# A change to a kernel

A Trainium2 kernel in raw Bass. Each change is traced through the code before it is run; then its result is given, and at the end why.

## The inputs

From the reference program:

~~~python
D_MODEL = 1024
BATCH = 1
SEQ = 256
DEPTH = 2
EPS = 1e-6
ROPE_THETA = 10000.0
D_FF = 2816
GDN_HEADS = 4
GDN_DK = 128
GDN_DV = 128
GDN_CONV = 4
GDN_CHUNK = 64
RET_HEADS = 4
RET_DK = 64
RET_DV = 128
RET_CHUNK = 64
DIL_HEADS = 4
DIL_DH = 128
DIL_PATTERNS = ((128, 1), (512, 4), (2048, 16))
DIFF_HEADS = 4
DIFF_DK = 64
DIFF_DV = 128
Q_BLOCK = 128
GDN_QK_W = GDN_HEADS * GDN_DK
GDN_V_W = GDN_HEADS * GDN_DV
GDN_CONV_W = 2 * GDN_QK_W + GDN_V_W
RET_QK_W = RET_HEADS * RET_DK
RET_V_W = RET_HEADS * RET_DV
IN0_SPLITS = (GDN_CONV_W, GDN_V_W, GDN_HEADS, GDN_HEADS, RET_QK_W, RET_QK_W, RET_V_W, RET_V_W)
IN0_W = sum(IN0_SPLITS)
MIX0_W = GDN_V_W + RET_V_W
DIL_W = DIL_HEADS * DIL_DH
DIFF_QK_W = DIFF_HEADS * 2 * DIFF_DK
DIFF_V_W = DIFF_HEADS * DIFF_DV
IN1_SPLITS = (DIL_W, DIL_W, DIL_W, DIFF_QK_W, DIFF_QK_W, DIFF_V_W)
IN1_W = sum(IN1_SPLITS)
MIX1_W = DIL_W + DIFF_V_W
N_EVEN = (DEPTH + 1) // 2
N_ODD = DEPTH // 2
MIX_WIDTH = 1024
A_GROUPS = 4
CHUNK = 128
def setup_inputs(seed=0):
    out = dict(first_inputs(seed))
    for name, value in second_inputs(seed + 1).items():
        if name != "x":
            out[name + "_2"] = value
    return out
def setup_inputs(seed=0):
    import zlib
    import numpy as np
    out = dict(_drawn_inputs(seed))
    spreads = {}
    factors = {'l1_lambda_k1': 8.271,
     'l1_lambda_k2': 7.46,
     'sgu_ln_b_2': 3.824,
     'rwkv_w2_2': 3.825,
     'nsa_cmp_pos_k_2': 8.0,
     'moe_router_b_2': 4.307,
     'l0_ffn2_norm': 2.779,
     'l1_ffn2_norm': 2.936,
     'rwkv_k_k_2': 2.763,
     'rwkv_gn_b_2': 3.156,
     'nsa_cmp_pos_v_2': 2.91,
     'l1_ffn1_norm': 4.294,
     'l1_mix_norm': 3.362,
     'l1_diff_norm': 3.317}
    for name, (base, spread) in spreads.items():
        noise = np.random.default_rng([zlib.crc32(name.encode()), seed]).standard_normal(out[name].shape)
        drawn = base * np.exp(spread * noise) if base else spread * noise
        out[name] = jnp.asarray(drawn.astype(out[name].dtype))
    for name, factor in factors.items():
        out[name] = (out[name] * factor).astype(out[name].dtype)
    return out
~~~

## The kernel

This version passes the check below. Parts that the changes do not touch are left out, as marked.

~~~python
import math
from contextlib import ExitStack
import numpy as np
import concourse.bass as bass
from concourse import mybir
F32 = mybir.dt.float32
F32R = mybir.dt.float32r
BF16 = mybir.dt.bfloat16
ACT = mybir.ActivationFunctionType
ALU = mybir.AluOpType
AX = mybir.AxisListType
P = 128
SEQ, D_MODEL, D_FF = 256, 1024, 2816
TT = SEQ // P
KT = D_MODEL // P
EXPERTS, D_EXPERT = 8, 1408
EPS = 1e-6
STEP = 3 * D_MODEL
COLS = STEP // KT
SLOTS = 3
PART = STEP // 3
TURN = 6
# ... lines 23 to 25 left out
CMP_N, CMP_PAD = 15, 16
# ... lines 27 to 30 left out
DELTA_T, DELTA_K = 4, 6
ATT_K = 8
RWKV_K, RWKV_T = 3, 5
SPARSE_K, SPARSE_T, SPARSE_C = 3, 6, 3
# ... lines 35 to 39 left out
        self.at, self.width = {}, 0
# ... lines 41 to 59 left out
    def __call__(self, label=None):
# ... lines 61 to 72 left out
def network_kernel(nc, x_in, stream, columns_in, rows_in, tables_in, gains_in, out, marks):
    ctx = ExitStack()
    with ctx:
        def sb(name, shape):
            return ctx.enter_context(nc.sbuf_tensor(name, shape, F32))
        def sem(name):
            return ctx.enter_context(nc.semaphore(name))
        ring = sb("ring", [P, SLOTS, STEP])
        X = sb("X", [P, TT, D_MODEL])
        hT_hi, hT_lo = (ctx.enter_context(nc.sbuf_tensor(n, [P, KT, SEQ], F32R)) for n in ("hT_hi", "hT_lo"))
        O = sb("O", [P, TT, D_MODEL])
# ... lines 84 to 92 left out
        warm, warm_exp, warm_silu = (sb(n, [P, 1]) for n in ("warm", "warm_exp", "warm_silu"))
        psum = ctx.enter_context(nc.psum_tensor("psum", [P, 8, 512], F32))
        class Arena:
# ... lines 96 to 100 left out
            def __call__(self, name, shape, dtype=F32):
                self.taken += 4 * math.prod(shape[1:])
                return self.own.enter_context(nc.sbuf_tensor(name, shape, dtype))
# ... lines 104 to 119 left out
        def table(name):
            return tables[:, TABLE[name]]
        def wide(ap, n):
            return ap.unsqueeze(len(ap.shape)).to_broadcast(list(ap.shape) + [n])
        def over(ap, n):
            return ap.unsqueeze(1).to_broadcast([ap.shape[0], n, ap.shape[1]])
        ident, ones = table("ident"), table("ones")
# ... lines 127 to 130 left out
        hi_last_ready = sem("hi_last_ready")
        lo_ready = sem("lo_ready")
        lo_last_ready = sem("lo_last_ready")
# ... lines 134 to 152 left out
        rwkv, sparse, moe, proj, inverse = (stages[n] for n in ("rwkv", "sparse", "moe", "proj", "inverse"))
        def after(label):
            name, n = marks.get(label, ("norm_tensor", 1))
            return progress[name].sem, n
        bank_of, bank_order = {}, []
        def open_bank(pe, label):
            n = len(bank_order)
            bank_of[label] = n % 8
            bank_order.append(label)
            if n >= 8 and bank_order[n - 8] is not None:
                pe.wait_ge(*after(f"used {bank_order[n - 8]}"))
            return psum[:, n % 8, :]
# ... lines 165 to 173 left out
        def bank(label):
            return psum[:, bank_of[label], :]
        first_step, total = [], 0
        for kind, _ in NETWORK:
# ... lines 178 to 184 left out
        def split_hi(act, g, gv, parts=range(3), freed=None):
# ... lines 186 to 201 left out
        def split_lo_last(pool, g, gv):
            k = in_ring(g, g)[0]
            pool.wait_ge(hi_last_ready, gv + 1)
            pool.tensor_tensor(part(w_lo, g, 2), ring[:, k, 2 * PART:STEP], part(w_hi, g, 2).bitcast(F32), ALU.subtract) \
                .then_inc(lo_last_ready, 1)
# ... lines 207 to 209 left out
        def three_passes(pe, out_, w, x, first, last):
            pe.matmul(out_, w[0], x[0], start=first, stop=False, skip_group_check=True)
            pe.matmul(out_, w[0], x[1], start=False, stop=False, skip_group_check=True)
            return pe.matmul(out_, w[1], x[0], start=False, stop=last, skip_group_check=True)
# ... lines 214 to 217 left out
        def keep_warm(pe, bank_, n):
            for _ in range(n):
                pe.matmul(bank_.rearrange("p (o c) -> p o c", o=2), idle_w, idle_x, start=True, stop=True, skip_group_check=True)
# ... lines 221 to 238 left out
        def norm_vector(dve, n):
# ... lines 240 to 243 left out
            for t, q in places(KT, range(TT)):
                dve.wait_ge(*after(f"norm {n} hi {t} {q}"))
                src = bank(f"norm {n} turn {t} {q}")
# ... lines 247 to 251 left out
        def norm_turned_scalar(act, n):
            for t, q in places(KT, range(TT)):
                act.wait_ge(*after(f"norm {n} turn {t} {q}"))
                src = bank(f"norm {n} turn {t} {q}")
# ... lines 256 to 267 left out
        def head_tensor(pe, n, pairs=PAIRS):
# ... lines 269 to 277 left out
        def head_scalar(act, n, pairs=PAIRS):
# ... lines 279 to 284 left out
        def head_vector(dve, n, pairs=PAIRS):
            hi, lo = operand(n)
            for p in pairs:
                dve.wait_ge(*after(f"norm {n} hi {p}"))
                for i in range(2):
                    k = 2 * p + i
                    dve.scalar_tensor_tensor(lo[:, k, :], head_bank(n, p)[:, i * SEQ:(i + 1) * SEQ], gain_of(n)[:, k:k + 1], hi[:, k, :].bitcast(F32),
                                             ALU.mult, ALU.subtract).then_inc(*norm.vector(f"norm {n} hT {k}"))
# ... lines 293 to 303 left out
        def stats_vector(dve, n, factor=None):
# ... lines 305 to 307 left out
            for t in range(TT):
                dve.tensor_scalar(rstd_diag[:, t, :], ident, rstd[:, t:t + 1], None, ALU.mult).then_inc(*norm.vector(f"norm {n} diag"))
# ... lines 310 to 320 left out
        def turn_tensor(pe, name, stage, tiles, sources, ts=range(TT), warm=(0, 0)):
            for t in ts:
                for q in range(0, tiles, 4):
                    b = open_bank(pe, f"{name} turn {t} {q}")
                    if q == 0:
                        keep_warm(pe, b, warm[t])
                        pe.wait_ge(*after(sources[t]))
                    for k in range(4):
                        last = pe.transpose(b[:, k * P:(k + 1) * P], O[:, t, (q + k) * P:(q + k + 1) * P], ident)
                    last.then_inc(*stage.tensor(f"{name} turn {t} {q}"))
        def turned(t, q):
            return (slice(None), slice(q, q + 4), slice(t * P, (t + 1) * P)), four(O[:, t, q * P:(q + 4) * P])
        def places(tiles, ts):
            return [(t, q) for t in ts for q in range(0, tiles, 4)]
        def turn_vector(dve, name, stage, tiles, ts=range(TT)):
            for t, q in places(tiles, ts):
                dve.wait_ge(*after(f"{name} hi {t} {q}"))
                at, _ = turned(t, q)
                dve.tensor_tensor(hT_lo[at], four(bank(f"{name} turn {t} {q}")), hT_hi[at].bitcast(F32), ALU.subtract) \
                   .then_inc(*stage.vector(f"{name} hT {t} {q}"))
                marks[f"used {name} turn {t} {q}"] = marks[f"{name} hT {t} {q}"]
        def turn_scalar(act, name, stage, tiles, ts=range(TT)):
            for t, q in places(tiles, ts):
                act.wait_ge(*after(f"{name} turn {t} {q}"))
                act.activation(hT_hi[turned(t, q)[0]], four(bank(f"{name} turn {t} {q}")), ACT.Copy).then_inc(*stage.scalar(f"{name} hi {t} {q}"))
# ... lines 346 to 351 left out
        def release(pe, name, s):
            pe.wait_ge(*after(f"{name} {s} last"))
            pe.nop().then_inc(early_used, 1)
            pe.nop().then_inc(steps_used, 1)
        K_COLS = {"delta": 2056, "attn": ATT_K * COLS, "rwkv": 1024, "sparse": 1048}
        def width(name, s):
            i = s - {"delta": DELTA_T, "rwkv": RWKV_T}.get(name, 0)
# ... lines 359 to 375 stand in the diff
                    elif s == 0 and k % 4 == 0 and k < tiles and (kind in "ka" or j == 0):
                        wait_hT(pe, source, j if kind in "ka" else TT - 1, k)
# ... lines 378 to 387 stand in the diff
                    release(pe, name, s - 1)
                if (s, j) == (0, 0) and after_first is not None:
                    after_first()
                if (s, j) in after_tile:
                    after_tile[s, j]()
                if isinstance(source, int) and "t" in kinds and s == 0 and j == len([x for x in proj_tiles(kinds) if x[0] == 0]) - 1:
# ... lines 394 to 398 left out
        def proj_copies_scalar(act, name, at, kinds, place, between={}, ahead=False, later={}):
            g0 = first_step[at]
            act.wait_ge(*after(f"norm {at} rstd"))
            for n, (s, kind, j) in enumerate(proj_tiles(kinds)):
# ... lines 403 to 408 left out
                if owner(n, kind) == 0:
                    act.wait_ge(*after(f"{name} {s} {j}"))
                    (dst, src), = place(s, j, bank(f"{name} {s} {j}"))
                    act.activation(dst, src, ACT.Copy, scale=rstd[:, j:j + 1]).then_inc(*proj.scalar(f"used {name} {s} {j}"))
        def proj_copies_vector(dve, name, at, kinds, place, between={}, ahead=False, later={}, lasts=(), row_at=None, scale_of=None):
            g0, row_kept = first_step[at], False
            for n, (s, kind, j) in enumerate(proj_tiles(kinds)):
# ... lines 416 to 421 left out
                if s in lasts and j == 0 and s + 1 < len(kinds) + ahead:
                    dve.wait_ge(lo_last_ready, g0 + s + 1)
# ... lines 424 to 448 left out
        def proj_pool(pool, g0, n, lasts=()):
            for g in range(g0 + 1, g0 + n):
                if g - g0 - 1 in lasts:
                    continue
                if g - g0 - 2 in lasts:
                    pool.wait_ge(lo_last_ready, g)
                split_lo_last(pool, g, g)
        def wait_proj(eng, name, kinds, steps=range(99)):
            tiles = [(owner(n, kind), s, j) for n, (s, kind, j) in enumerate(proj_tiles(kinds)) if s in steps]
# ... lines 458 to 464 stand in the diff
            heads = {(1, 0): lambda: head_tensor(pe, at + 1, (0,)), (2, 0): lambda: head_tensor(pe, at + 1, (1, 2))}
            routes = {(1, 0): lambda: route_turn_tensor(pe, at + 1, 0), (1, 1): lambda: router_tensor(pe, range(0, 2), True),
                      (2, 0): lambda: [route_turn_tensor(pe, at + 1, p) for p in (1, 2)]}
            proj_tensor(pe, f"{name} out", g0, "k" * OUT_STEPS, name, tiles, after_first=after_first, warm=warm,
                        after_tile=heads if into_ffn else routes, keep_last=into_ffn, begun=begun)
        def out_scalar(act, at, name, done, stage, tiles=KT, meanwhile=None, ahead=False, turned=None):
# ... lines 471 to 497 left out
        def out_pool(pool, at, first=0):
# ... lines 499 to 504 left out
        def out_vector(dve, name, at, ahead=1):
# ... lines 506 to 509 left out
            for s, kind, j in proj_tiles("k" * OUT_STEPS):
                if j == 0 and ahead <= s + 1 and g0 + s + 1 < moe_first:
                    split_lo(dve, g0 + s + 1, g0 + s + 1)
                c0, c1 = s * COLS, min((s + 1) * COLS, D_MODEL)
# ... lines 514 to 532 left out
        def out_turn_vector(dve, name, at, stage, tiles=KT, meanwhile=None):
# ... lines 534 to 545 left out
        for kind, _ in NETWORK:
            ffn_steps_before.append(n_ff)
            n_ff += STEPS[kind] if kind in ("ffn", "moe") else 0
        def ffn_loop(eng, n, step):
            turns = (n - 2) // TURN
# ... lines 551 to 737 left out
        def inverse_tensor(pe, name, T, U, Y, AM, warm=0, meanwhile=None, at_level={}):
# ... lines 739 to 819 left out
        def delta_tensor(pe, at):
# ... lines 821 to 912 left out
            out_tensor(pe, "delta", at,
                       after_first=lambda: turn_tensor(pe, "delta", delta, KT, gated, range(TT - 1, TT), warm=(0, 3)), warm=10)
        def delta_scalar(act, at):
            def does(label, *args, **kw):
                act.activation(*args, **kw).then_inc(*delta.scalar(label))
# ... lines 918 to 937 left out
            between = {s + 2: lambda s=s: activate(s) for s in range(DELTA_T)}
# ... lines 939 to 980 left out
        def delta_vector(dve, at):
            def does(label, op, *args, wait=None):
                op(*args).then_inc(*delta.vector(label))
# ... lines 984 to 1031 left out
            between = {s + 1: lambda s=s: convolve(s) for s in range(DELTA_T)}
# ... lines 1033 to 1075 left out
            dve.wait_ge(*after("delta ks"))
# ... lines 1077 to 1092 left out
        UNIT = 3 * P
# ... lines 1094 to 1106 left out
        ident_bf16 = ident.bitcast(BF16).rearrange("p (c two) -> p c two", two=2)[:, :, 1]
        bias_bf16 = table("bias").bitcast(BF16).rearrange("p (b c two) -> p b c two", c=P, two=2)[:, :, :, 1]
        def masked_max_vector(dve, stage, name, units, scale, small):
            for i, u in enumerate(units):
                dve.wait_ge(*after(f"{u}"))
                dve.tensor_reduce(small[:, i, :], bank(u)[:, 0:UNIT].rearrange("p (b c) -> p b c", c=P), AX.X, ALU.max).then_inc(*stage.vector())
# ... lines 1113 to 1129 left out
                marks[f"{name} exp {u}"] = marks[f"{name} exp"]
        def softmax_tail_vector(dve, stage, name, S, small):
            dve.wait_ge(*after(f"{name} exp"))
            dve.tensor_copy(small[:, :, 2], small[:, :, 1]).then_inc(*stage.vector())
# ... lines 1134 to 1147 stand in the diff
            pe.wait_ge(*after(source))
            for j in range(3):
                ins = pe.transpose(b[:, j * P:(j + 1) * P], s[:, j * P:(j + 1) * P], ident)
            ins.then_inc(*stage.tensor(label))
        def unit_blocks(s, t):
            return [s[:, 0:P]] if t == 0 else [s[:, P:2 * P], s[:, 2 * P:UNIT]]
# ... lines 1154 to 1165 left out
        DILATED, DIFF = 0, 1
        Q_COLS, V_COLS = {DIFF: 0, DILATED: 1024}, {DIFF: 2048, DILATED: 2560}
# ... lines 1168 to 1171 left out
        def attention_tensor(pe, at):
            g0 = first_step[at]
            def turn_groups(side):
                for t in range(TT):
                    for qk in range(2):
# ... lines 1177 to 1182 left out
                        ins.then_inc(*attn.tensor(f"attn turned {t} {i}"))
            def scores(i):
                if i < 2:
                    for t in range(TT):
                        for qk in range(2):
                            pe.wait_ge(*after(f"used attn turned {t} {2 * min(i, 1) + qk}"))
# ... lines 1189 to 1195 left out
            def mixed(side, t):
                b = bank(f"attn o {side} {t}") if (side, t) == (DIFF, 0) else open_bank(pe, f"attn o {side} {t}")
                for u in A_SIDES[side]:
                    pe.wait_ge(*after(f"used attn pt {u}"))
# ... lines 1200 to 1212 left out
            proj_tensor(pe, "attn", g0, A_KINDS, at,
                        between={3: lambda: turn_groups(DIFF), 4: lambda: scores(1), 5: lambda: scores(2), 6: lambda: turn_groups(DILATED)},
                        after_tile={(7, 0): lambda: scores(0)})
# ... lines 1216 to 1228 left out
        def attention_scalar(act, at):
            def does(label, *args, **kw):
                act.activation(*args, **kw).then_inc(*attn.scalar(label))
# ... lines 1232 to 1241 left out
            def exps(i):
                softmax_scalar(act, attn, f"attn {i}", *(x[:, 4 * i:4 * i + 4, :] for x in (a_S, a_max, a_sum)))
# ... lines 1244 to 1249 left out
            proj_copies_scalar(act, "attn", at, A_KINDS, a_place, {0: lam, 6: lambda: (by_channel(DILATED), exps(2))},
                               later={4: lambda: by_channel(DIFF), 6: lambda: exps(1)}, ahead=True)
# ... lines 1252 to 1269 left out
        def attention_vector(dve, at):
            def does(label, op, *args):
                op(*args).then_inc(*attn.vector(label))
# ... lines 1273 to 1279 left out
            def rotate(i):
                side, qk = divmod(i, 2)
                c0, dim = Q_COLS[side] + 512 * qk, (128, 64)[side]
                half = dim // 2
                wait_proj(dve, "attn", A_KINDS, range(c0 // COLS, (c0 + 511) // COLS + 1))
                for t in range(TT):
                    rope_vector(dve, attn, a_tok[:, t, c0:c0 + 512].rearrange("p (h d) -> p h d", d=dim), half,
                                table(f"cos{half}")[:, half * t:half * t + half], table(f"sin{half}")[:, half * t:half * t + half],
                                a_rope.rearrange("p (i h c) -> p i h c", i=4, c=half))
                    marks[f"attn rope {t} {i}"] = (attn.vector.name, attn.vector.n)
# ... lines 1290 to 1294 left out
            def scores(i):
                softmax_head_vector(dve, attn, f"attn {i}", a_S[:, 4 * i:4 * i + 4, :], A_GROUPS[i], (128 if i == 0 else 64) ** -0.5,
                                    table("bias_dil" if i == 0 else "bias"), a_max[:, 4 * i:4 * i + 4, :])
# ... lines 1298 to 1325 left out
            proj_copies_vector(dve, "attn", at, A_KINDS, a_place,
                               {5: lambda: rotate(1), 6: lambda: (combine(1), combine(2), scores(0))},
                               later={2: lambda: rotate(2), 3: lambda: (rotate(3), lam()), 4: lambda: rotate(0), 5: lambda: scores(1), 6: lambda: scores(2)}, lasts=range(ATT_K))
            for u in A_SIDES[DIFF]:
                dve.wait_ge(*after(f"attn pt {u}"))
# ... lines 1331 to 1347 left out
        SLOTS8 = 8
        with Arena() as take:
            out_parity = (first_step[[n for n, (kind, _) in enumerate(NETWORK) if kind == "sparse"][0]] + SPARSE_K + SPARSE_T + SPARSE_C) % 2
            n_half = []
# ... lines 1352 to 1358 left out
            n_qn = take("n_qn", [P, 4, SEQ])
            n_tok = take("n_tok", [P, TT, SPARSE_K * COLS])
# ... lines 1361 to 1363 left out
            n_qr = take("n_qr", [P, 4, SEQ])
            n_kt = take("n_kt", [P, 2, SEQ])
            n_zb_hi, n_zb_lo = ([take(f"n_zb_{n}{i}", [P, 16 + 3, 2, CMP_PAD], F32R) for i in range(2)] for n in ("hi", "lo"))
            n_hid = [take(f"n_hid{i}", [P, 2, 2 * CMP_PAD]) for i in range(2)]
            n_hv = take("n_hv", [P, 2, 4, 2 * CMP_PAD])
# ... lines 1369 to 1375 stand in the diff
        n_rope = O_flat[:, 1536:1792].rearrange("p (i h c) -> p i h c", i=4, c=8)
        n_row2 = O_flat[:, 1792:2048]
        n_rows = n_rows_[0:2 * CMP_PAD]
# ... lines 1379 to 1386 stand in the diff
            return n_S0 if i == 0 else n_group(i)
        N_KINDS = "k" * SPARSE_K + "t" * (SPARSE_T - 1) + "u"
        KS, VS, KW, VW, GL = 512, 640, 768, 896, 1024
# ... lines 1390 to 1410 left out
        def slot_rows(s):
            return slice(64 * (s % 2), 64 * (s % 2) + 64)
        def sparse_tensor(pe, at):
            g0 = first_step[at]
            def turn_plain():
# ... lines 1416 to 1423 left out
            def turn_rotated():
                for t in range(TT):
                    pe.wait_ge(*after(f"sparse rope {t}"))
                    b = open_bank(pe, f"sparse qr {t}")
                    for i in range(4):
                        ins = pe.transpose(b[:, i * P:(i + 1) * P], n_tok[:, t, i * P:(i + 1) * P], ident)
                    ins.then_inc(*sparse.tensor(f"sparse qr {t}"))
                    b = open_bank(pe, f"sparse kt {t}")
# ... lines 1432 to 1460 stand in the diff
                w = [x[:, g % 2, :].rearrange("p (q c) -> p q c", q=12) for x in (w_hi, w_lo)]
                for block_ in range(12 * s, min(12 * s + 12, 32)):
                    which, l = divmod(block_, 16)
                    if l == 0:
                        b = open_bank(pe, f"sparse hid {which}")
                        pe.wait_ge(*after(f"sparse zb {which}"))
                    windows = [x[which].rearrange("p l h n -> p (l h n)")[:, 2 * CMP_PAD * l:2 * CMP_PAD * l + P] for x in (n_zb_hi, n_zb_lo)]
                    ins = three_passes(pe, b[:, 0:2 * P], windows, [x[:, block_ % 12, :] for x in w], l == 0, l == 15)
                    if l == 15 or block_ % 12 == 11:
                        ins.then_inc(*sparse.tensor(f"sparse hid {which}" if l == 15 else f"sparse c {s} last"))
# ... lines 1471 to 1486 stand in the diff
                                    n_hid[0][:, i, kv * CMP_PAD:(kv + 1) * CMP_PAD], start=i == 0, stop=i == 1)
            ins.then_inc(*sparse.tensor("sparse kcmp"))
            pe.wait_ge(*after("sparse hv"))
            b = open_bank(pe, "sparse vcmp")
            for i in range(2):
# ... lines 1492 to 1536 stand in the diff
            def plain():
                for t in range(TT):
                    act.wait_ge(*after(f"sparse qn {t}"))
                    does(f"used sparse qn {t}", n_qn[:, :, t * P:(t + 1) * P], four(bank(f"sparse qn {t}")), ACT.Copy)
            def gate():
                wait_proj(act, "sparse", N_KINDS, range(SPARSE_K))
                does("sparse gate", n_gate.rearrange("p t b s -> p t (b s)"), n_tok[:, :, GL:GL + 24], ACT.Sigmoid)
                act.activation(warm[:, :], eps, ACT.Exp)
            def rotated():
                for t in range(TT):
                    act.wait_ge(*after(f"sparse qr {t}"))
                    does(f"used sparse qr {t}", n_qr[:, :, t * P:(t + 1) * P], four(bank(f"sparse qr {t}")), ACT.Copy)
                    act.wait_ge(*after(f"sparse kt {t}"))
# ... lines 1550 to 1571 stand in the diff
            act.activation(warm[:, :], eps, ACT.Exp)
            for which in range(2):
# ... lines 1574 to 1600 stand in the diff
        def sparse_vector(dve, at):
            def does(label, op, *args):
                op(*args).then_inc(*sparse.vector(label))
            def settle():
                dve.wait_ge(*sparse.vector.so_far())
            does(None, dve.memset, n_pad[:, :, 0:2], 0.0)
# ... lines 1607 to 1612 stand in the diff
                for c0, heads in ((0, 8), (KS, 2), (KW, 2)):
                    rope_vector(dve, sparse, n_tok[:, t, c0:c0 + 64 * heads].rearrange("p (h d) -> p h d", d=64), 8,
                                table("cos8")[:, 8 * t:8 * t + 8], table("sin8")[:, 8 * t:8 * t + 8], n_rope[:, :, 0:heads, :])
                marks[f"sparse rope {t}"] = (sparse.vector.name, sparse.vector.n)
            def windows():
                wait_proj(dve, "sparse", N_KINDS, range(SPARSE_K, SPARSE_K + 2))
# ... lines 1619 to 1633 left out
            def squared_row():
                does(None, dve.tensor_tensor, n_row2, rstd_row[:, :], rstd_row[:, :], ALU.mult)
                settle()
# ... lines 1637 to 1643 left out
            def largest(i):
                masked_max_vector(dve, sparse, f"sparse {i}", N_GROUPS[i], 64 ** -0.5, n_max[:, 4 * i:4 * i + 4, :])
            def weights(i):
                S, r = n_exps(i), n_sum[:, 4 * i:4 * i + 4, :]
                softmax_tail_vector(dve, sparse, f"sparse {i}", S, r)
                for b in range(3):
                    gate = n_gate[:, 0 if b == 0 else 1, 1 + i // 2, 4 * (i % 2):4 * (i % 2) + 4]
                    does(None, dve.tensor_tensor, r[:, :, b], r[:, :, b], gate, ALU.mult)
# ... lines 1652 to 1685 stand in the diff
            settle()
            does("sparse c less max", dve.tensor_tensor, sc, sc, wide(n_cs[:, 0, :], CMP_PAD), ALU.subtract)
# ... lines 1688 to 1695 stand in the diff
            settle()
            does(None, dve.tensor_reduce, n_cs[:, 1, :], sc, AX.X, ALU.add)
            settle()
# ... lines 1699 to 1703 left out
            does(None, dve.tensor_tensor, by_token, by_token, n_gate[:, :, 0, :], ALU.mult)
            settle()
            does("sparse pc", dve.tensor_tensor, sc, sc, wide(n_cs[:, 1, :], CMP_PAD), ALU.mult)
# ... lines 1707 to 1713 stand in the diff
            r_flat = {}
            def eights(*names):
                for name in names:
# ... lines 1717 to 1753 left out
        def r_place(s, j, b):
            if s < RWKV_T:
                return [(r_pb[:, 3 * s + j, 1:1 + SEQ], b[:, 0:SEQ])]
            c0 = (s - RWKV_T) * COLS
# ... lines 1758 to 1760 left out
        def rwkv_tensor(pe, at):
            g0 = first_step[at]
            def lora():
                w2 = col("lora")
                for name, rows_, label in (("w", slice(0, 64), "rwkv tanh"), ("a", slice(64, P), "rwkv mixed 0")):
                    for i in range(2):
                        b = open_bank(pe, f"rwkv {name} {i}")
                        if i == 0:
                            pe.wait_ge(*after(label))
# ... lines 1770 to 1914 left out
            def does(label, *args, **kw):
                act.activation(*args, **kw).then_inc(*rwkv.scalar(label))
# ... lines 1917 to 1937 left out
            def exps():
                act.wait_ge(*after("rwkv exponents"))
                act.wait_ge(*after("rwkv kn"))
                does(None, r_f[:, :], r_f[:, :], ACT.Exp, scale=NEG_ROOT_E)
                does("rwkv e2", r_e2[:, :, :], r_c[:, :, :], ACT.Exp, scale=-NEG_ROOT_E)
                does("rwkv e1p", r_ld[:, :, :], r_ld[:, :, :], ACT.Exp, scale=NEG_ROOT_E)
                act.wait_ge(*after("rwkv e2"))
                does("rwkv exp", r_c[:, :, :], r_c[:, :, :], ACT.Exp, scale=NEG_ROOT_E)
# ... lines 1946 to 2039 left out
            def does(label, op, *args):
                op(*args).then_inc(*rwkv.vector(label))
# ... lines 2042 to 2243 left out
        def route_turn_tensor(pe, n, p, ts=range(TT)):
# ... lines 2245 to 2251 left out
        def router_tensor(pe, ks, first=False):
# ... lines 2253 to 2260 left out
        def route_copy_scalar(act, p, ts=range(TT)):
# ... lines 2262 to 2577 left out
            def does(label, op, *args):
                op(*args).then_inc(*moe.vector(label))
# ... lines 2580 to 2716 left out
                  "sparse": {"tensor": sparse_tensor, "scalar": sparse_scalar, "vector": sparse_vector, "pool": sparse_pool}}
# ... lines 2718 to 2862 left out
    at = 0
# ... lines 2864 to 2983 left out
    for _ in range(2):
# ... lines 2985 to 2990 left out
~~~

## The check

Each version is built for the chip and then run in the instruction-level simulator with its race detector on. The run must end, and the outputs must be finite and agree with the reference within bounds. A version can fail by a data race, a semaphore race, a deadlock, NaN or inf, wrong values, a read of memory that it has not written, or a refusal by the build. The simulator fills memory that was never written with NaN and refuses most reads of bytes that still belong to an earlier tile. The race detector takes semaphore waits and drains, with what follows from them, as order. Queue order serves between TensorE's matmuls and transposes, except in the row-tile case below; on another engine it does not order a compute instruction's write after an earlier compute instruction's read, whatever the distance. It also counts as data races, when nothing orders them, two engines on one PSUM bank and 32-partition quadrant, reads included; two matmuls from different row tiles of one tiling mode into one bank and quadrant; and two Pool instructions in which different Q7 cores both read or both write the same 16 partitions, the cores being counted from each operand's start partition. A wait on an engine's compute instruction covers its earlier compute instructions. Most reads of SBUF or PSUM bytes last written under another tensor's name are refused, padding included.

## Change 1, to the kernel above

~~~diff
--- before.py
+++ after.py
@@ -359,17 +359,16 @@
             return min(COLS, K_COLS.get(name, D_MODEL) - i * COLS)
         def owner(n, kind):
             return {"k": n % 2, "a": 0}.get(kind, 1)
-        def proj_tensor(pe, name, g0, kinds, source, tiles=KT, between={}, after_first=None, warm=0, after_tile={}, keep_last=False, begun=()):
+        def proj_tensor(pe, name, g0, kinds, source, tiles=KT, between={}, after_first=None, warm=0, after_tile={}, keep_last=False, begun={}):
             for s, kind, j in proj_tiles(kinds):
                 g = g0 + s
                 w = [x[:, g % 2, :].rearrange("p (k c) -> p k c", k=KT) for x in (w_hi, w_lo)]
-                b = bank(f"{name} {s} {j}") if (s, j) in begun else open_bank(pe, f"{name} {s} {j}")
+                b = None if (s, j) in begun else open_bank(pe, f"{name} {s} {j}")
                 if (s, j) == (0, 0):
                     keep_warm(pe, b, warm)
                 if j == 0:
                     wait_split(pe, g)
-                ks = range(tiles if (s, j) in begun else KT)
-                for k in ks:
+                for k in range(KT) if (s, j) not in begun else ():
                     if isinstance(source, int):
                         if s == 0 and j == 0:
                             pe.wait_ge(*after(f"norm {source} hT {k}"))
@@ -378,10 +377,12 @@
                     if kind in "ka":
                         c = width(name, s)
                         ins = three_passes(pe, b[:, 0:c], [x[:, k, j * P:(j + 1) * P] for x in (hT_hi, hT_lo)],
-                                           [x[:, k, 0:c] for x in w], k == 0 and (s, j) not in begun, k == ks[-1])
+                                           [x[:, k, 0:c] for x in w], k == 0, k == KT - 1)
                     else:
                         ins = three_passes(pe, b[:, 0:SEQ], [x[:, k, j * P:(j + 1) * P] for x in w],
                                            [x[:, k, :] for x in (hT_hi, hT_lo)], k == 0, k == KT - 1)
+                if (s, j) in begun:
+                    ins = begun[s, j]()
                 ins.then_inc(*proj.tensor(f"{name} {s} {j}"))
                 marks[f"{name} {s} last"] = marks[f"{name} {s} {j}"]
                 if j == 0 and s > 0:
@@ -458,7 +459,7 @@
             for mine in range(2):
                 for _, s, j in [x for x in tiles if x[0] == mine][-1:]:
                     eng.wait_ge(*after(f"used {name} {s} {j}"))
-        def out_tensor(pe, name, at, tiles=KT, after_first=None, warm=0, turns=2, begun=()):
+        def out_tensor(pe, name, at, tiles=KT, after_first=None, warm=0, turns=2, begun={}):
             g0, into_ffn = first_step[at] + STEPS[NETWORK[at][0]] - OUT_STEPS, NETWORK[at + 1][0] == "ffn"
             if into_ffn:
                 skip_banks(0 if after_first is None else 8 - turns)
@@ -1134,14 +1135,18 @@
             dve.wait_ge(*stage.vector.so_far())
             dve.reciprocal(small, small).then_inc(*stage.vector())
             dve.wait_ge(*stage.vector.so_far())
-        def scores_tensor(pe, stage, label, q, k, masked=False):
+        def scores_tensor(pe, stage, label, q, k):
             b = open_bank(pe, label)
-            pe.matmul(b[:, 0:P], q[:, 0:P], k[:, 0:P], start=True, stop=not masked, skip_group_check=masked)
-            ins = pe.matmul(b[:, P:UNIT], q[:, P:SEQ], k, start=not masked, stop=not masked, skip_group_check=masked)
-            if masked:
-                ins = pe.matmul(b[:, 0:UNIT].rearrange("p (b c) -> p b c", c=P)[:, 0::2, :], ident_bf16, bias_bf16[:, 0::2, :],
-                                start=False, stop=True, skip_group_check=True)
-            ins.then_inc(*stage.tensor(label))
+            pe.matmul(b[:, 0:P], q[:, 0:P], k[:, 0:P], start=True, stop=True)
+            pe.matmul(b[:, P:UNIT], q[:, P:SEQ], k, start=True, stop=True).then_inc(*stage.tensor(label))
+        def masked_scores_tensor(pe, stage, units):
+            for label, _, _ in units:
+                b = open_bank(pe, label)
+                pe.matmul(b[:, 0:UNIT].rearrange("p (b c) -> p b c", c=P)[:, 0::2, :], ident_bf16, bias_bf16[:, 0::2, :],
+                          start=True, stop=False, skip_group_check=True)
+            for label, q, k in units:
+                pe.matmul(bank(label)[:, 0:P], q[:, 0:P], k[:, 0:P], start=False, stop=False, skip_group_check=True)
+                pe.matmul(bank(label)[:, P:UNIT], q[:, P:SEQ], k, start=False, stop=True, skip_group_check=True).then_inc(*stage.tensor(label))
         def turn_unit_tensor(pe, stage, label, s, source, warm=0):
             b = open_bank(pe, label)
             keep_warm(pe, b, warm)
@@ -1369,7 +1374,7 @@
             n_gate = take("n_gate", [P, TT, 3, SLOTS8])
             n_max, n_sum = (take(f"n_{i}", [P, 16, 3]) for i in ("max", "sum"))
             n_cs = take("n_cs", [P, 2, 16])
-            n_kcmp = take("n_kcmp", [P, CMP_PAD])
+            n_kcmp = take("n_kcmp", [P, 2, CMP_PAD])
         O_flat = O.rearrange("p t c -> p (t c)")
         n_S0 = O_flat[:, 0:4 * UNIT].rearrange("p (u c) -> p u c", u=4)
         n_zb = [O_flat[:, 512 * i:512 * i + 512].rearrange("p (l h n) -> p l h n", h=2, n=CMP_PAD) for i in range(2)]
@@ -1379,8 +1384,6 @@
         n_vcmp = n_rows_.rearrange("p i c -> p (i c)").rearrange("p (s d) -> p s d", d=64)
         n_sc = n_z[0].rearrange("p i t -> p (i t)")[:, 0:TT * SLOTS8 * CMP_PAD].rearrange("p (t s n) -> p t s n", t=TT, n=CMP_PAD)
         n_pct = n_z[1].rearrange("p i t -> p (i t)")[:, 0:TT * P].rearrange("p (t c) -> p t c", t=TT)
-        def n_unit(u):
-            return n_half[u // 8][:, u % 8, :]
         def n_group(i):
             return n_half[i // 2][:, 4 * (i % 2):4 * (i % 2) + 4, :]
         def n_exps(i):
@@ -1432,29 +1435,33 @@
                     for i, c0 in enumerate((KS, KW)):
                         ins = pe.transpose(b[:, i * P:(i + 1) * P], n_tok[:, t, c0:c0 + P], ident)
                     ins.then_inc(*sparse.tensor(f"sparse kt {t}"))
-            def scores(i):
+            def scores(i, pairs=range(2)):
                 pe.wait_ge(*after("used sparse kt 1"))
+                for p in pairs:
+                    masked_scores_tensor(pe, sparse, [(f"sparse s {u}", n_qr[slot_rows(u), u % SLOTS8 // 2, :], n_kt[slot_rows(u), u // SLOTS8, :])
+                                                      for u in (4 * i + 2 * p, 4 * i + 2 * p + 1)])
+            def turn_units(i, warm=0):
                 for u in range(4 * i, 4 * i + 4):
-                    s = u % SLOTS8
-                    scores_tensor(pe, sparse, f"sparse s {u}", n_qr[slot_rows(s), s // 2, :], n_kt[slot_rows(s), u // SLOTS8, :], masked=True)
-            def turn_units(i):
-                for u in range(4 * i, 4 * i + 4):
-                    turn_unit_tensor(pe, sparse, f"sparse pt {u}", n_exps(i)[:, u % 4, :], f"sparse p {i}")
-            def products(i, ts=range(TT)):
+                    turn_unit_tensor(pe, sparse, f"sparse pt {u}", n_exps(i)[:, u % 4, :], f"sparse p {i}", warm if u == 4 * i else 0)
+            def products(i):
                 for u in range(4 * i, 4 * i + 4):
                     pe.wait_ge(*after(f"used sparse pt {u}"))
                     br, s = divmod(u, SLOTS8)
-                    for t in ts:
-                        for j, pt in enumerate(unit_blocks(n_unit(u), t)):
-                            v = (VS, VW)[br] + 64 * (s % 2)
-                            pe.matmul(bank(f"sparse o {t}")[:, 64 * s:64 * s + 64], pt, n_tok[:, j, v:v + 64], start=u == 0 and j == 0, stop=False,
-                                      skip_group_check=True)
-            def finish(t):
+                    c0, v = SEQ * (s // 2 % 2), (VS, VW)[br] + 64 * (s % 2)
+                    o = bank(f"sparse o {s // 4}")[slot_rows(s), c0:c0 + SEQ]
+                    pt = n_exps(i)[:, u % 4, :]
+                    pe.matmul(o, n_tok[:, 0, v:v + 64], pt[:, 0:SEQ], start=br == 0 and s % 4 < 2, stop=False, skip_group_check=True)
+                    ins = pe.matmul(o[:, P:SEQ], n_tok[:, 1, v:v + 64], pt[:, SEQ:UNIT], start=False, stop=False, skip_group_check=True)
+                return ins
+            def compressed(b):
                 pe.wait_ge(*after("used sparse vcmp"))
-                pe.wait_ge(*after(f"used sparse pct {t}"))
-                pe.matmul(bank(f"sparse o {t}"), n_pct[:, t, :], n_vcmp.rearrange("p s d -> p (s d)"), start=False, stop=True,
-                          skip_group_check=True).then_inc(*sparse.tensor(f"sparse o {t}"))
-            proj_tensor(pe, "sparse", g0, N_KINDS, at, between={2: turn_plain, 4: turn_rotated, 5: lambda: scores(0)})
+                pe.wait_ge(*after("used sparse pct"))
+                for c in range(2):
+                    ins = pe.matmul(bank(f"sparse o {b}")[:, SEQ * c:SEQ * (c + 1)], n_vcmp[:, 4 * b + 2 * c:4 * b + 2 * c + 2, :].rearrange("p s d -> p (s d)"),
+                                    n_pct.rearrange("p t c -> p (t c)"), start=False, stop=False, skip_group_check=True)
+                return ins
+            proj_tensor(pe, "sparse", g0, N_KINDS, at,
+                        between={2: turn_plain, 4: turn_rotated, 5: lambda: scores(0), 8: lambda: turn_units(0)})
             for s in range(SPARSE_C):
                 g = g0 + SPARSE_K + SPARSE_T + s
                 wait_split(pe, g)
@@ -1471,16 +1478,19 @@
                 if s == SPARSE_C - 1:
                     marks[f"sparse c {s} last"] = marks["sparse hid 1"]
                 release(pe, "sparse c", s)
-            scores(1)
+            scores(2)
             for which in range(2):
+                b = open_bank(pe, f"sparse hid turned {which}")
+                if which == 0:
+                    keep_warm(pe, b, 4)
                 pe.wait_ge(*after(f"used sparse hid {which}"))
-                b = open_bank(pe, f"sparse hid turned {which}")
                 for i in range(2):
                     ins = pe.transpose(b[:, 2 * CMP_PAD * i:2 * CMP_PAD * (i + 1)], n_rows[:, which, i * P:(i + 1) * P], ident[0:2 * CMP_PAD, 0:2 * CMP_PAD])
                 ins.then_inc(*sparse.tensor(f"sparse hid turned {which}"))
-            turn_units(0)
+            scores(1)
+            b = open_bank(pe, "sparse kcmp")
+            keep_warm(pe, b, 4)
             pe.wait_ge(*after("used sparse hid turned 1"))
-            b = open_bank(pe, "sparse kcmp")
             for kv in range(2):
                 for i in range(2):
                     ins = pe.matmul(b[64 * kv:64 * kv + 64, 0:CMP_PAD], col("cmp_k2")[:, 64 * i:64 * i + 64],
@@ -1492,45 +1502,50 @@
                 ins = pe.matmul(b[:, 0:64], n_hv[:, i, :, :].rearrange("p j n -> p (j n)"), col("cmp_v2")[:, 64 * i:64 * i + 64],
                                 start=i == 0, stop=i == 1)
             ins.then_inc(*sparse.tensor("sparse vcmp"))
-            scores(2)
+            b = open_bank(pe, "sparse cs")
+            keep_warm(pe, b, 4)
             pe.wait_ge(*after("used sparse kcmp"))
-            for par in range(2):
-                b = open_bank(pe, f"sparse cs {par}")
-                for t in range(TT):
-                    for j in range(4):
-                        c0 = (4 * t + j) * CMP_PAD
-                        ins = pe.matmul(b[:, c0:c0 + CMP_PAD], n_qn[slot_rows(par), j, t * P:(t + 1) * P], n_kcmp[slot_rows(par), :],
-                                        start=True, stop=True)
-                ins.then_inc(*sparse.tensor(f"sparse cs {par}"))
-            turn_units(1)
+            for t in range(TT):
+                for j in range(4):
+                    c0 = (4 * t + j) * 2 * CMP_PAD
+                    ins = pe.matmul(b[:, c0:c0 + 2 * CMP_PAD], n_qn[:, j, t * P:(t + 1) * P], n_kcmp.rearrange("p i n -> p (i n)"), start=True, stop=True)
+            ins.then_inc(*sparse.tensor("sparse cs"))
             scores(3)
-            turn_units(2)
-            for t in range(TT):
-                b = open_bank(pe, f"sparse pct {t}")
-                pe.wait_ge(*after("sparse pc"))
-                pe.transpose(b[:, 0:P], n_sc[:, t, :, :].rearrange("p s n -> p (s n)"), ident).then_inc(*sparse.tensor(f"sparse pct {t}"))
-            for t in range(TT):
-                open_bank(pe, f"sparse o {t}")
-            for i in range(3):
-                products(i)
+            turn_units(2, 4)
+            turn_units(1, 4)
+            for b in range(2):
+                open_bank(pe, f"sparse o {b}")
+            keep_warm(pe, bank("sparse o 0"), 8)
+            products(0)
+            products(2)
+            b = open_bank(pe, "sparse pct")
+            pe.wait_ge(*after("sparse pc"))
+            for t in range(TT):
+                ins = pe.transpose(b[:, t * P:(t + 1) * P], n_sc[:, t, :, :].rearrange("p s n -> p (s n)"), ident)
+            ins.then_inc(*sparse.tensor("sparse pct"))
             turn_units(3)
-            products(3, (0,))
-            finish(0)
-            products(3, (1,))
-            finish(1)
+            products(1)
+            compressed(0).then_inc(*sparse.tensor("sparse o 0"))
+            compressed(1)
+            products(3).then_inc(*sparse.tensor("sparse o 1"))
             g = g0 + len(N_KINDS) + SPARSE_C
             w = [x[:, g % 2, :].rearrange("p (k c) -> p k c", k=KT) for x in (w_hi, w_lo)]
-            def conv_part(t):
-                b = open_bank(pe, f"sparse out 0 {t}")
+            def out_part(t, ks, first=False, last=False):
+                for k in ks:
+                    ins = three_passes(pe, bank(f"sparse out 0 {t}")[:, 0:COLS], [x[:, k, t * P:(t + 1) * P] for x in (hT_hi, hT_lo)],
+                                       [x[:, k, 0:COLS] for x in w], first and k == ks[0], last and k == ks[-1])
+                return ins
+            for t in range(TT):
+                open_bank(pe, f"sparse out 0 {t}")
                 wait_split(pe, g)
                 pe.wait_ge(*after("sparse conv"))
-                for k in range(4, KT):
-                    three_passes(pe, b[:, 0:COLS], [x[:, k, t * P:(t + 1) * P] for x in (hT_hi, hT_lo)], [x[:, k, 0:COLS] for x in w], k == 4, False)
-            conv_part(0)
-            turn_tensor(pe, "sparse", sparse, 4, [f"used sparse o {t}" for t in range(TT)], ts=(0,))
-            conv_part(1)
-            turn_tensor(pe, "sparse", sparse, 4, [f"used sparse o {t}" for t in range(TT)], ts=(1,))
-            out_tensor(pe, "sparse", at, 4, begun=((0, 0), (0, 1)))
+                out_part(t, range(4, KT), first=True)
+            def rest(t):
+                pe.wait_ge(*after("used sparse o 0"))
+                out_part(t, range(0, 2))
+                pe.wait_ge(*after("used sparse o 1"))
+                return out_part(t, range(2, 4), last=True)
+            out_tensor(pe, "sparse", at, 4, begun={(0, t): lambda t=t: rest(t) for t in range(TT)})
         def sparse_scalar(act, at):
             def does(label, *args, **kw):
                 act.activation(*args, **kw).then_inc(*sparse.scalar(label))
@@ -1550,22 +1565,26 @@
                     does(f"used sparse kt {t}", n_kt[:, :, t * P:(t + 1) * P],
                          bank(f"sparse kt {t}")[:, 0:2 * P].rearrange("p (i c) -> p i c", i=2), ACT.Copy)
             def exps(i):
-                if i == 1:
+                if i == 2:
                     act.wait_ge(*after("sparse hid 1"))
                 mine = slice(4 * i, 4 * i + 4)
                 masked_exp_scalar(act, sparse, f"sparse {i}", N_GROUPS[i], n_exps(i), 64 ** -0.5, n_max[:, mine, :], n_sum[:, mine, :])
             def turned_units(i):
                 for u in range(4 * i, 4 * i + 4):
                     act.wait_ge(*after(f"sparse pt {u}"))
-                    does(f"used sparse pt {u}", n_unit(u), bank(f"sparse pt {u}")[:, 0:UNIT], ACT.Copy)
+                    does(f"used sparse pt {u}", n_exps(i)[:, u % 4, :], bank(f"sparse pt {u}")[:, 0:UNIT], ACT.Copy)
+            def output(b):
+                act.wait_ge(*after(f"sparse o {b}"))
+                does(f"sparse hi {b}", hT_hi[:, 2 * b:2 * b + 2, :], bank(f"sparse o {b}").rearrange("p (c t) -> p c t", c=2), ACT.Copy)
             def hidden(which):
                 act.wait_ge(*after(f"sparse hid {which}"))
                 does(f"used sparse hid {which}", n_rows[:, which, :], bank(f"sparse hid {which}")[0:2 * CMP_PAD, 0:2 * P], ACT.Gelu_apprx_tanh)
             proj_copies_scalar(act, "sparse", at, N_KINDS, n_place, {2: plain}, ahead=True,
-                               later={4: gate, 5: rotated, 7: lambda: exps(0)})
+                               later={4: gate, 5: rotated, 6: lambda: exps(0)})
             c0 = first_step[at] + len(N_KINDS)
-            for g in range(c0 + 1, c0 + SPARSE_C):
-                split_hi(act, g, g)
+            split_hi(act, c0 + 1, c0 + 1)
+            turned_units(0)
+            split_hi(act, c0 + 2, c0 + 2)
             hidden(0)
             split_hi(act, c0 + SPARSE_C, c0 + SPARSE_C)
             hidden(1)
@@ -1574,27 +1593,22 @@
                 act.wait_ge(*after(f"sparse hid turned {which}"))
                 does(f"used sparse hid turned {which}", n_hid[which].rearrange("p i c -> p (i c)"),
                      bank(f"sparse hid turned {which}")[:, 0:4 * CMP_PAD], ACT.Copy)
+            exps(2)
+            act.wait_ge(*after("sparse kcmp"))
+            for kv in range(2):
+                does("used sparse kcmp", n_kcmp[64 * kv:64 * kv + 64, kv, :], bank("sparse kcmp")[64 * kv:64 * kv + 64, 0:CMP_PAD], ACT.Copy)
             exps(1)
-            act.wait_ge(*after("sparse kcmp"))
-            does("used sparse kcmp", n_kcmp[:, :], bank("sparse kcmp")[:, 0:CMP_PAD], ACT.Copy)
-            turned_units(0)
-            exps(2)
             act.wait_ge(*after("sparse c less max"))
             does("sparse c exp", n_sc[:, :, :, :], n_sc[:, :, :, :], ACT.Exp)
+            turned_units(2)
+            exps(3)
             turned_units(1)
-            exps(3)
-            turned_units(2)
-            for t in range(TT):
-                act.wait_ge(*after(f"sparse pct {t}"))
-                does(f"used sparse pct {t}", n_pct[:, t, :], bank(f"sparse pct {t}")[:, 0:P], ACT.Copy)
+            act.wait_ge(*after("sparse pct"))
+            does("used sparse pct", n_pct.rearrange("p t c -> p (t c)"), bank("sparse pct")[:, 0:2 * P], ACT.Copy)
             turned_units(3)
-            def turned():
-                turn_scalar(act, "sparse", sparse, 4)
-            act.wait_ge(*after("sparse o 0"))
-            does("used sparse o 0", O[:, 0, 0:512], bank("sparse o 0"), ACT.Copy)
-            act.wait_ge(*after("sparse o 1"))
-            does("used sparse o 1", O[:, 1, 0:512], bank("sparse o 1"), ACT.Copy)
-            out_scalar(act, at, "sparse", "used sparse o 1", sparse, 4, ahead=1, turned=turned)
+            output(0)
+            output(1)
+            out_scalar(act, at, "sparse", "sparse o 1", sparse, 4, ahead=1, turned=lambda: None)
         def sparse_pool(pool, at):
             pool.wait_ge(lo_last_ready, first_step[at] + len(N_KINDS) + SPARSE_C + 1)
             out_pool(pool, at)
@@ -1607,6 +1621,7 @@
             for which in range(2):
                 for x in (n_zb_hi, n_zb_lo):
                     does(None, dve.memset, x[which][:, 16:, :, :].bitcast(F32), 0.0)
+            does("sparse kcmp clear", dve.memset, n_kcmp[:, :, :], 0.0)
             def rotate(t):
                 dve.wait_ge(*after(f"sparse qn {t}"))
                 wait_proj(dve, "sparse", N_KINDS, range(SPARSE_K))
@@ -1652,34 +1667,33 @@
                 settle()
                 does(f"sparse p {i}", dve.tensor_tensor, blocks(S), blocks(S), wide(r.rearrange("p u b -> p (u b)"), P), ALU.mult)
             proj_copies_vector(dve, "sparse", at, N_KINDS, n_place, ahead=True, lasts=range(len(N_KINDS)), row_at=1, scale_of=n_scale,
-                               later={3: lambda: (squared_row(), rotate(0)), 4: lambda: rotate(1), 5: windows, 6: lambda: largest(0)})
+                               later={3: lambda: (squared_row(), rotate(0)), 4: lambda: rotate(1), 5: windows, 7: lambda: weights(0)},
+                               between={5: lambda: largest(0)})
             wait_proj(dve, "sparse", N_KINDS)
             c0 = first_step[at] + len(N_KINDS)
             split_lo(dve, c0 + 1, c0 + 1)
             split_lo_last(dve, c0 + 1, c0 + 1)
-            weights(0)
             split_lo(dve, c0 + 2, c0 + 2)
-            split_lo_last(dve, c0 + 2, c0 + 2)
+            dve.wait_ge(hi_last_ready, c0 + 3)
+            dve.nop().then_inc(lo_last_ready, 1)
             tap(0)
             settle()
             split_lo(dve, c0 + 3, c0 + 3)
             split_lo_last(dve, c0 + 3, c0 + 3)
-            largest(1)
+            largest(2)
             dve.wait_ge(*after("used sparse hid turned 1"))
             for i in range(2):
                 does("sparse hv", dve.tensor_copy, n_hv[:, i, :, :], over(n_hid[1][:, i, :], 4))
             tap(1)
+            largest(1)
             dve.wait_ge(*after("sparse vcmp"))
             does("used sparse vcmp", dve.tensor_tensor, n_vcmp[:, :, :], over(bank("sparse vcmp")[:, 0:64], 8), wide(table("cmp_block"), 64), ALU.mult)
-            weights(1)
-            largest(2)
-            by_parity = n_sc.rearrange("p t (j two) n -> p t j two n", two=2)
-            for par in range(2):
-                dve.wait_ge(*after(f"sparse cs {par}"))
-                for t in range(TT):
-                    src = bank(f"sparse cs {par}")[:, 64 * t:64 * t + 64].rearrange("p (j n) -> p j n", j=4)
-                    does(f"used sparse cs {par}", dve.scalar_tensor_tensor, by_parity[:, t, :, par, :], src, 64 ** -0.5,
-                         over(table("cmp_bias")[:, CMP_PAD * t:CMP_PAD * (t + 1)], 4), ALU.mult, ALU.add)
+            weights(2)
+            dve.wait_ge(*after("sparse cs"))
+            for t in range(TT):
+                src = bank("sparse cs")[:, P * t:P * (t + 1)].rearrange("p (s n) -> p s n", s=SLOTS8)
+                does("used sparse cs", dve.scalar_tensor_tensor, n_sc[:, t, :, :], src, 64 ** -0.5,
+                     over(table("cmp_bias")[:, CMP_PAD * t:CMP_PAD * (t + 1)], SLOTS8), ALU.mult, ALU.add)
             settle()
             sc = n_sc.rearrange("p t s n -> p (t s) n")
             does(None, dve.tensor_reduce, n_cs[:, 0, :], sc, AX.X, ALU.max)
@@ -1688,8 +1702,8 @@
             tap(2)
             settle()
             does(None, dve.tensor_tensor, n_conv[:, :, :], n_conv[:, :, :], n_bg[:, :, :], ALU.mult)
-            weights(2)
             largest(3)
+            weights(1)
             dve.wait_ge(*after("sparse c exp"))
             for t in range(TT):
                 does(None, dve.tensor_tensor, n_sc[:, t, :, :], n_sc[:, t, :, :], over(table("cmp_mask")[:, CMP_PAD * t:CMP_PAD * (t + 1)], 8), ALU.mult)
@@ -1707,7 +1721,10 @@
             does(None, dve.tensor_copy, hT_hi[:, 4:8, :], n_conv[:, :, :])
             weights(3)
             does("sparse conv", dve.tensor_tensor, hT_lo[:, 4:8, :], n_conv[:, :, :], hT_hi[:, 4:8, :].bitcast(F32), ALU.subtract)
-            turn_vector(dve, "sparse", sparse, 4)
+            for b in range(2):
+                dve.wait_ge(*after(f"sparse hi {b}"))
+                does(f"used sparse o {b}", dve.tensor_tensor, hT_lo[:, 2 * b:2 * b + 2, :], bank(f"sparse o {b}").rearrange("p (c t) -> p c t", c=2),
+                     hT_hi[:, 2 * b:2 * b + 2, :].bitcast(F32), ALU.subtract)
             out_vector(dve, "sparse", at)
         with Arena() as take:
             out_at = [n for n, (kind, _) in enumerate(NETWORK) if kind == "rwkv"][0]
~~~

### Trace

1. Hunks, in order.
- `proj_tensor`: tiles in `begun` open no bank and run no k loop; `begun[s, j]()` supplies `ins`.
- `out_tensor`: `begun` becomes a dict.
- `scores_tensor` loses masking. `masked_scores_tensor` opens a pair of banks, writes the bias, then the scores.
- `n_kcmp` becomes `[P, 2, 16]`; `n_unit` goes.
- PE: transposed outputs in `sparse o b`, one `cs` bank, one `pct` bank, new order 0, 2, 1, 3, `out_part`.
- ACT: copies back into `n_exps`, `output(b)` into `hT_hi`, new order.
- DVE: `n_kcmp` memset, `largest(0)` at between 5, `weights(0)` at later 7, a `nop` increment on `lo_last_ready`, `hT_lo` from the o banks.

2. `begun`. At (0, 0), `b` is None and `keep_warm(pe, b, warm)` has warm 0, so its loop is empty. `rest(t)` returns the last `three_passes` result, so `ins.then_inc` has an instruction. `bank("sparse out 0 t")` was opened before `out_tensor`.

3. Does bias first lose anything? It has `start=True` on blocks 0 and 2 (columns 0:128, 256:384). Bits of block 1 are clear. Scores with `start=False` add on blocks 0 and 2 and overwrite block 1, the rule the Trainium skill's PSUM page gives. The pair's units use rows 0-63 and 64-127 but different banks; the bias is a K=128 matmul, another tiling mode.

4. `largest(0)` at between 5, `windows` at later 5. `n_S0` is `O_flat[:, 0:1536]`; `n_zb` is `O_flat[:, 0:1024]`. Could `exps(0)` write over `n_zb` before `windows` ends? That depends on whether later 5 precedes between 5, and the lines are left out. Attention shows the order: `combine(2)` is at between 6 and needs `scores(2)` at later 6; `rotate(1)` at between 5 waits for step 5, while each later-s rotation needs only steps up to s-1. So later 5 comes first, and the max that `exps` waits for is issued after `windows`.

5. Waits in the projection. PE `scores(0)` waits for `used sparse kt 1` (ACT later 5). DVE `largest(0)` follows it, ACT `exps(0)` is later 6, `weights(0)` later 7, PE `turn_units(0)` between 8. Each waits for an earlier place, so there is no cycle.

6. Banks, numbered from step 4 with three tiles a t step and two assumed for u: t4 0-2, qr/kt 3-6, t5 7-9, s0-3 10-13, t6 14-16, t7 17-19, u 20-21, pt0-3 22-25, hid 26-27, s8-11 28-31, hid turned 32-33, s4-7 34-37, kcmp 38, vcmp 39, cs 40, s12-15 41-44, pt8-11 45-48, pt4-7 49-52, o 53-54, pct 55, pt12-15 56-59, out 60-61.
- 36 waits for s8: `exps(2)` needs `largest(2)`, before `largest(1)` on DVE.
- 42 waits for s4: `exps(1)`, which needs nothing on PE later than `sparse kcmp`, already issued.
- 48 waits for cs, read by DVE after `weights(2)`.
- 49 waits for s12: `exps(3)` is after `turned_units(2)`, whose transposes are issued.
- 57 waits for pt4, in `turned_units(1)`.
- 61 waits for o 0; ACT `output(0)` and the DVE subtract need only the issued `sparse o 0`.
No cycle appears; one more u tile would shift no wait onto a later instruction.

7. `n_kcmp`. The memset covers all 32 columns. ACT writes `[64*kv.., kv, :]` after `exps(2)`, which waits for DVE maxima issued after the memset, so the writes are ordered. `cs` for j gives columns `(4t+j)*32 + 16*i`, head `2j+i`; the reader splits `P*t:P*(t+1)` as eight by 16. At t=1, j=3, i=1 the column is 240 and the head 7. Zeros remove the other half's rows.

8. Output products. s=0: rows 0-63, columns 0:256, start clears quadrants 0-1. s=1 starts quadrants 2-3. s=2,3 use columns 256:512 with clear bits and overwrite. The second matmul adds key block 1 at queries 128:256, matching `[q0k0, q1k0, q1k1]`. br=1 and `compressed` add. For bank 1, s%4 < 2 starts s=4,5 again, and `products(1)` is first there. `compressed` covers `n_vcmp` slots 4b+2c and 4b+2c+1, giving chunk 2b+c, the order of `hT_hi[:, 2b+c]`. No matmul carries stop, but that skill page calls `last_mm` without effect, and the group check is skipped.

9. In-place copies. ACT overwrites `n_exps(i)` only after `sparse pt u`, whose transpose waited for `sparse p i`. The moved `sparse hid 1` wait stands in `exps(2)`, before `exps(1)` on ACT, so both halves stay guarded. Reuse of `n_half` by later splits is guarded by done = `sparse o 1`, on the last product of `products(3)`. The aliasing lines are left out.

10. `dve.nop().then_inc(lo_last_ready, 1)`. Data first: step 2 uses blocks 24-31, `% 12` = 0-7, columns 0:2048 = 2*PART, so the third part is never read. Semaphore next: `split_lo_last(c0 + 1)` takes it to c0+2, the nop to c0+3. Could the nop count early and satisfy PE's wait for c0+2? The PSUM page warns that a nop increment does not signal completion. Its `hi_last_ready >= c0 + 3` wait follows ACT's later split, with `turned_units(0)` between, but no printed line makes that follow the DVE subtraction. The increments are both DVE's in program order, and under the check a wait on an engine's instruction covers earlier ones. On silicon the margin is only time; in the check this likely stands. It stays the weakest spot.

11. `hT`. Act writes chunks 0-3 after `sparse o b`; DVE waits for `sparse hi b`, so both engines never read one bank together. PE reads chunks 0-1 after `used sparse o 0`, 2-3 after `used sparse o 1`, chunks 4-7 after `sparse conv`. Removed `turn_tensor` waits have no remaining printed user; `turned=lambda: None` matches.

12. Weighing. No certain fault was found. The riskiest new item is the nop increment, possible on some schedules only; next is the O overlap, closed by the `combine(2)` order. The riskiest new access, PE's read of `hT_lo[:, 0:2]`, is closed by `pe.wait_ge(*after("used sparse o 0"))`. The forecast is that it passes, with a semaphore race as the main alternative.

Verdict before the run: it passes the check (chance of passing: 72 in 100).

### Result

The version failed with a semaphore race.

~~~text
SemaphoreRace: DVE (I-22970) increments semaphore 109:lo_last_ready from 156 to 157 and is not ordered after SP (I-26056)'s wait for it >= 156, which can be met by DVE (I-22964) (incremented it to 156) and also by this update: on hardware the wait may pass after either.
~~~

## Trying a fix

The message says that a DVE increment takes `lo_last_ready` from 156 to 157 without being ordered after SP's wait for 156 or after DVE's increment to 156. By the printed code, `split_lo_last(dve, c0 + 1, c0 + 1)` supplies c0 + 2 = 156, and `dve.nop().then_inc(lo_last_ready, 1)` supplies 157. The nop is sequencer-only: its increment can fire while that subtraction is still running, so SP's wait can pass on the wrong event. Its `hi_last_ready` wait does not order it after the subtraction. The change's nop replaced an engine instruction. A repair needs an increment completing after earlier DVE work. Waiting for 156 before the nop would mend the count. PE's nops in `release` already follow a wait.

~~~diff
--- before.py
+++ after.py
@@ -1676,5 +1676,6 @@
             split_lo(dve, c0 + 2, c0 + 2)
             dve.wait_ge(hi_last_ready, c0 + 3)
-            dve.nop().then_inc(lo_last_ready, 1)
+            dve.tensor_tensor(part(w_lo, c0 + 2, 2)[:, 0:1], ring[:, in_ring(c0 + 2, c0 + 2)[0], 2 * PART:2 * PART + 1],
+                              part(w_hi, c0 + 2, 2).bitcast(F32)[:, 0:1], ALU.subtract).then_inc(lo_last_ready, 1)
             tap(0)
             settle()
~~~

A one-column subtraction is a DVE engine instruction, so its increment to 157 comes after the one to 156, as with the full subtraction before the change, and a wait on it covers the earlier `split_lo`. The unused third part stays otherwise unsubtracted, and the count is unchanged. New risks are the slice of `part`, whose definition is left out but must match a two-dimensional ring slice, and a second fault in the reordered sparse stages that this message hid. Chance of passing: 80 in 100.

The patched version passed the check.

The run confirms that a DVE engine instruction in place of the nop closes the race; the patched version was not run on a chip. The patch cures the fault and keeps the change but for one subtracted column. "A repair needs an increment completing after earlier DVE work" asks more than the message does: a wait for 156 before the nop would order the increments. That cure was not tested alone.

## Why change 1 failed

The deciding rule has two parts. An increment that a `wait_ge` did not count is safe when it is ordered after the wait, or after the increments that the wait counted. By the Trainium skill's PSUM page, a nop runs on the sequencer, which waits only until earlier instructions are dispatched, so program order supplies neither.

Before the change, `split_lo_last(dve, c0 + 2, c0 + 2)` carried the increment on a `tensor_tensor`, which completes behind the earlier one in DVE's strict FIFO.

By that page a chip is exposed too: SP may act while the third part of `ring` is still being read, likely by refilling it. That was not run.

The trace in hindsight. Step 10 found the place, `dve.nop().then_inc(lo_last_ready, 1)`, and asked the right question, then closed it wrongly. It relied on "a wait on an engine's instruction covers earlier ones" and on both increments being DVE's in program order. Without a wait or an explicit drain before it, that cover needs an increment that fires when an engine instruction completes, and the step had just cited the warning that a nop's does not.

"In the check this likely stands" was assumed, although the step had noted that no printed line makes ACT's later split follow the DVE subtraction. It also considered only a wait on PE; the message names one on SP.

Its data argument holds: blocks 24 to 31 use columns 0:2048, so the third part is not needed in that step. Step 12 called the nop possible on some schedules only, yet the check reports a missing order without needing the bad schedule to occur.

To carry over. When an engine instruction that carries a semaphore increment is replaced by a nop, check each wait that the nop's increment could satisfy too early. The nop must be ordered after that wait, or after the increments that the wait counted. A wait on the same engine's earlier increment is one way, and a chain of waits that follows from either is another. Program order does not supply this where the counted increment is on an engine instruction, and a wait on another engine's semaphore supplies it only where that engine's increment is itself so ordered.
